# A change to a kernel

A Trainium2 kernel in Tile for eight cores. Each change is traced through the code before it is run; then its result is given, and at the end why.

## The inputs

From the reference program:

~~~python
D_MODEL = 1024
BATCH = 1
SEQ = 1024
DEPTH = 1
GRID_W = 64
D_MIX = D_MODEL
D_CONV = D_MIX // 2
D_ATTN = D_MIX - D_CONV
HEAD_DIM = 64
N_HEADS = D_ATTN // HEAD_DIM
CONV_WIDTH = 31
NA_ROWS = 8
NA_COLS = 16
D_FF = -(-8 * D_MODEL // (3 * 256)) * 256
D_IN = 2 * D_CONV + 3 * D_ATTN
EPS = 1e-6
kernel_name = "hybrid_conformer_conv_neighbourhood_attn_block"
_drawn_inputs = setup_float32
def setup_float32(seed: int = 0) -> dict:
    key = jax.random.key(0)
    ks = jax.random.split(key, 16)
    f32 = jnp.float32
    n = lambda k, shape, s: (jax.random.normal(k, shape, f32) * s).astype(f32)
    return {
        "x": n(ks[0], (BATCH, SEQ, D_MODEL), 1.0),
        "norm1_g": 1.0 + n(ks[1], (DEPTH, D_MODEL), 0.02),
        "w_in": n(ks[2], (DEPTH, D_MODEL, D_IN), D_MODEL ** -0.5),
        "q_norm_g": 1.0 + n(ks[3], (DEPTH, HEAD_DIM), 0.02),
        "k_norm_g": 1.0 + n(ks[4], (DEPTH, HEAD_DIM), 0.02),
        "rpb": n(ks[5], (DEPTH, N_HEADS, 2 * NA_ROWS - 1, 2 * NA_COLS - 1), 0.1),
        "dw_kernel": n(ks[6], (DEPTH, CONV_WIDTH, D_CONV), CONV_WIDTH ** -0.5),
        "dw_bias": n(ks[7], (DEPTH, D_CONV), 0.02),
        "conv_ln_g": 1.0 + n(ks[8], (DEPTH, D_CONV), 0.02),
        "conv_ln_b": n(ks[9], (DEPTH, D_CONV), 0.02),
        "w_out": n(ks[10], (DEPTH, D_MIX, D_MODEL), D_MIX ** -0.5),
        "norm2_g": 1.0 + n(ks[11], (DEPTH, D_MODEL), 0.02),
        "w_gate": n(ks[12], (DEPTH, D_MODEL, D_FF), D_MODEL ** -0.5),
        "w_up": n(ks[13], (DEPTH, D_MODEL, D_FF), D_MODEL ** -0.5),
        "w_down": n(ks[14], (DEPTH, D_FF, D_MODEL), D_FF ** -0.5),
    }
def setup_float32(seed=0):
    import zlib
    import numpy as np
    out = dict(_drawn_inputs(seed))
    spreads = {}
    factors = {'norm1_g': 5.151,
     'q_norm_g': 8.0,
     'k_norm_g': 8.0,
     'rpb': 5.783,
     'dw_bias': 11.391,
     'conv_ln_g': 19.796,
     'conv_ln_b': 19.197,
     'norm2_g': 4.093}
    for name, (base, spread) in spreads.items():
        noise = np.random.default_rng([zlib.crc32(name.encode()), seed]).standard_normal(out[name].shape)
        drawn = base * np.exp(spread * noise) if base else spread * noise
        out[name] = __import__('jax').numpy.asarray(drawn.astype(out[name].dtype))
    for name, factor in factors.items():
        out[name] = (out[name] * factor).astype(out[name].dtype)
    return out
def setup_inputs():
    return {k: jnp.asarray(v).astype(jnp.bfloat16) for k, v in setup_float32(0).items()}
~~~

## The kernel

This version passes the check below.

~~~python
import re
import ml_dtypes
import numpy as np
import concourse.bass as bass
from concourse import mybir
from concourse.libnrt import (
    PhysicalAddress,
    get_dma_mask_from_physical,
    logical_to_physical_core_id,
)
G = [list(range(8))]
BF = mybir.dt.bfloat16
F32 = mybir.dt.float32
ACT = mybir.ActivationFunctionType
ALU = mybir.AluOpType
AX = mybir.AxisListType
POOL = mybir.EngineType.Pool
SP = mybir.EngineType.SP
AE = mybir.EngineType.Activation
EPS = 1e-6
NEG = -1e30
def input_shard_spec():
    every = ("core_a", "core_b", "hbm")
    return {
        "rpb": (None, every, None, None),
        "dw_kernel": (None, None, every),
        "dw_bias": (None, every),
        "w_gate": (None, None, "hbm"),
        "w_up": (None, None, "hbm"),
        "w_down": (None, None, "hbm"),
    }
def phys(arm, r):
    lg = arm.logical
    return logical_to_physical_core_id(lg - lg % 8 + r, arm.node_id_4 & 1, trn_type="TRN2")
def route(arm, r):
    dst = phys(arm, r)
    pa = PhysicalAddress.from_phys(dst, node_id=arm.node_id_4)
    return dict(
        pid=pa.pnc,
        routing_id=arm.pa.rid,
        dma_engine_mask=get_dma_mask_from_physical(arm.pa.phys, dst),
    )
def n_inc(arm, src, dst):
    return bin(get_dma_mask_from_physical(phys(arm, src), phys(arm, dst))).count("1")
def bc(ap, dims):
    return bass.AP(tensor=ap.tensor, offset=ap.offset, ap=[list(ap.ap[0])] + [list(d) for d in dims])
ORDER = (
    "zag1a:P zqk1a:P zag0a:P zag1b:P zqk1b:P tg1:A U1:D zag0b:P qsq1:A pss1:P tg0:A zqk0a:P loadL:A U0:D "
    "zqk0b:P Ln1:A cv1_0:P qsq0:A cv1_1:P Ex1:A pss0:P Ln0:A k1:D cv1_2:P cv1_3:P Ex0:A q1:D cv0_0:P k0:D "
    "s7:P s6:P co1:A cv0_1:P sb7:D s4:P cv0_2:P p7:A sb6:D cv0_3:P q0:D p6:A s2:P rd7:D n7:P sb4:D xi0:P "
    "co0:A s5:P s1:P rd6:D T7:P sb2:D bc:P xi3:P p4:A s0:P sb5:D s3:P n6:P sb0:D zv0_0:P zv0_1:P p2:A "
    "sb3:D zv0_2:P zv0_3:P p5:A rd4:D rd2:D n2:P pb7:D on0:A T6:P pm:P sb1:D p0:A zv1_0:P zv1_1:P zv1_2:P "
    "n4:P rd5:D xc:D T4:P p1:A xq:D n5:P zv1_3:P pvv:P rd0:D p3:A pb4:D T2:P n0:P rd1:D T5:P on1:A lnv:D "
    "n1:D lnr:P rd3:D T0:P pb2:D v7:P loadS:A pb5:D T1:P pln:P n3:P pb0:D pb1:D v5:P yc0:D v0:P T3:P "
    "pb6:A yc1:D v1:P pb3:A v2:P yt0:D v6:P si0:A v4:P v3:P yt1:D sa1:A xi1:P sa0:D xi2:P xc01_1:P si1:A "
    "xc01_0:P xc01_3:P xc23_0:P ba:P xc23_3:P xc23_2:P xc01_2:P xc23_1:P xa0:P x2_0:A xa2:P x2_2:A xa1:P "
    "tr0:P h2_0:D xa3:P x2_1:A tr2:P h2_2:D tr1:P gu0:P h2_1:D x2_3:D gu2:P tr3:P h2_3:D gu1:P gu3:P "
).split()
BANKS = (
    "zag0:2 zqk0:3 qss0:0 pc0:0 zv0:0 po0:3 zag1:0 zqk1:1 qss1:0 pc1:2 zv1:2 po1:2 s0:7 pT0:3 s1:5 pT1:5 "
    "s2:3 pT2:0 s3:3 pT3:1 s4:2 pT4:5 s5:1 pT5:1 s6:4 pT6:7 s7:1 pT7:2 pm:3 pvv:3 pln:0 px0:4 ph0:4 px1:1 "
    "ph1:1 px2:0 ph2:0 px3:6 ph3:6 gu0:4 gu1:3 gu2:2 pw:4 pp:5 pb:4 xT0:6 xT1:7 pR2:1 gu3:0 gu4:4 gu5:3 "
    "gu6:2 gu7:0 gu8:4 gu9:3 gu10:2 pd0:5 pd1:6 pd2:5 pd3:6 pd4:5 "
).split()
def constants():
    ident = np.eye(128, dtype=np.float32)
    p = np.arange(128)
    jbig = (p[:, None] + np.arange(248)[None, :] == 183).astype(np.float32)
    blk = (p[:, None] // 64 == p[None, :] // 64).astype(np.float32)
    i2 = (p[:, None] % 64 == np.arange(64)[None, :]).astype(np.float32)
    qr, qc = p // 8, p % 8
    st = np.clip(qr - 4, 0, 8)
    kr = np.arange(16)
    row = np.where((kr[None] >= st[:, None]) & (kr[None] < st[:, None] + 8), 0.0, NEG)
    u = np.arange(24)
    col = np.where((u[None] >= qc[:, None]) & (u[None] <= qc[:, None] + 15), 0.0, NEG)
    rest = np.concatenate([jbig, blk, i2, row, col], axis=1).astype(np.float32)
    return ident.astype(ml_dtypes.bfloat16), rest.astype(ml_dtypes.bfloat16)
def kernel(tc, ins, outs):
    nc = tc.nc
    x, w_in, out = ins["x"][0], ins["w_in"][0], outs[0][0]
    c_ident, c_rest = constants()
    d_ident = nc.inline_tensor(c_ident, name="c_ident")
    d_rest = nc.inline_tensor(c_rest, name="c_rest")
    bank_of = dict(kv.split(":") for kv in BANKS)
    with tc.sbuf_pool(name="sb", bufs=1) as sb, tc.psum_pool(name="ps", bufs=1) as ps, \
            tc.sbuf_pool(name="wk", bufs=2) as wk:
        def T(shape, dt, name):
            return sb.tile(shape, dt, name=name)
        def PS(shape, dt, name):
            return ps.tile(shape, dt, name=name, tag="b" + bank_of[name])
        ident = T([128, 128], BF, "ident")
        rest = T([128, 248 + 128 + 64 + 16 + 24], BF, "rest")
        jbig, blk1 = rest[:, 0:248], rest[:, 248:376]
        i2, rowm, colm = rest[:, 376:440], rest[:, 440:456], rest[:, 456:480]
        xown = T([128, 1024], BF, "xown")
        xt = T([128, 1024], BF, "xt")
        win = T([128, 8, 5, 64], BF, "win")
        prg = T([8, 128], BF, "prg")
        prm = T([53, 128], BF, "prm")
        f2 = T([128, 24], BF, "f2")
        wo = T([128, 8, 1024], BF, "wo")
        wg = T([128, 8, 1408], BF, "wg")
        wu = T([128, 8, 1408], BF, "wu")
        wd = T([128, 22, 512], BF, "wd")
        ho = T([128, 2, 512], BF, "ho")
        hT = [T([128, 8, 512], BF, f"hT{i}") for i in range(2)]
        mixc = T([128, 4, 128], BF, "mixc")
        mixa = T([128, 4, 128], BF, "mixa")
        x2res = T([128, 2, 512], BF, "x2res")
        h2o = T([128, 8, 128], BF, "h2o")
        h2p = T([128, 8, 128], BF, "h2p")
        rp2 = T([128, 128], F32, "rp2")
        act = T([128, 11, 256], BF, "act")
        actp = T([128, 11, 256], BF, "actp")
        fin = T([128, 8, 1024], BF, "fin")
        ACTP = [(0, 4), (4, 8), (8, 11)]
        with tc.collective(
            replica_groups=G,
            shared_outs=[hT[0][:], hT[1][:], mixc[:], mixa[:], x2res[:], h2p[:], rp2[:], actp[:], fin[:]],
            sems=13,
        ) as cc:
            s_c, s_a, s_h, s_x, s_r = cc.sems[0:5]
            s_act = cc.sems[5:8]
            s_f = cc.sems[8:11]
            s_z = cc.sems[11:13]
            wiv = w_in.rearrange("(k p) (g n) -> p k g n", p=128, g=5)
            def ld(o, i):
                return nc.sync.dma_start(out=o, in_=i)
            def ldw(g):
                ld(win[:, :, g, :], wiv[:, :, g, bass.ds(pid * 64, 64)])
            xv = x.rearrange("(r cb c) d -> cb r c d", r=16, cb=8)
            for arm in tc.SwitchCoreId([SP], n=128):
                ld(xt[:], xv[arm.logical % 8])
            nc.scalar.dma_start(out=ident[:], in_=d_ident[:, :])
            nc.scalar.dma_start(out=prg[:], in_=ins["norm1_g"][0].rearrange("(k p) -> k p", p=128))
            nc.scalar.preload_act_table_set("natural_log_exp_and_others")
            pid = nc.sync.partition_id()
            for g in range(4):
                ldw(g)
            par = nc.sync.snap(pid % 2)
            opar = nc.sync.snap(1 - par)
            nc.vector.memset(prm[:], 0.0)
            nc.vector.memset(f2[:], 0.0)
            def ldq(o, i):
                return nc.gpsimd.dma_start(out=o, in_=i)
            rp = ins["rpb"][0, 0]
            ldq(prm[2 + 2:2 + 33, 0:64], ins["dw_kernel"][0])
            ldq(prm[2 + 1:2 + 32, 64:128], ins["dw_kernel"][0])
            ldq(rest[:], d_rest[:, :])
            ldq(f2[0:120, :], bass.AP(tensor=rp.tensor, offset=rp.offset, ap=[[31, 15], [1, 8], [1, 24]]))
            for h in range(2):
                ldq(prm[0:1, 64 * h:64 * h + 64], ins["q_norm_g" if h == 0 else "k_norm_g"][:, :])
            for h in range(2):
                ld(prm[1:2, 64 * h:64 * h + 64], ins["dw_bias"][:, :])
            ld(prm[36:44, :], ins["norm2_g"][0].rearrange("(k p) -> k p", p=128))
            for i, nm in enumerate(("conv_ln_g", "conv_ln_b")):
                ld(prm[44 + 4 * i:48 + 4 * i, :], ins[nm][0].rearrange("(r a p) -> a r p", r=8, a=4))
            wov = ins["w_out"][0].rearrange("(h r a p) n -> h a r p n", h=2, r=8, a=4)
            def ld_wo():
                nc.gpsimd.memset(win[0:1, 0, 4, 0:2], 0.0)
                nc.gpsimd.memset(wo[0:1, :, 0:2], 0.0)
                ldw(4)
                for h in range(2):
                    for a in range(4):
                        ld(wo[:, 4 * h + a, :], wov[h, a])
                ld(xown[:], x.rearrange("(p c) d -> c p d", c=8)[bass.ds(pid, 1)].squeeze(0))
            gv = ins["w_gate"][0].rearrange("(k p) n -> p k n", p=128)
            uv = ins["w_up"][0].rearrange("(k p) n -> p k n", p=128)
            FFC = [(0, 256), (256, 640), (640, 1024), (1024, 1408)]
            def ld_ff(c):
                lo, hi = FFC[c]
                ld(wg[:, :, lo:hi], gv[:, :, lo:hi])
                ld(wu[:, :, lo:hi], uv[:, :, lo:hi])
            def ld_ff_after(c):
                lo = FFC[c][0]
                nc.gpsimd.memset(wg[0:1, 0, lo:lo + 2], 0.0)
                nc.gpsimd.memset(wu[0:1, 0, lo:lo + 2], 0.0)
                ld_ff(c)
            epsb = T([128, 1], F32, "epsb")
            nc.vector.memset(epsb[:], EPS)
            identf = T([128, 128], F32, "identf")
            mhalf = T([128, 1], F32, "mhalf")
            nc.vector.memset(mhalf[:], -0.5)
            avg = T([128, 128], BF, "avg")
            nc.vector.memset(avg[:], 1.0 / 512)
            ones_v = T([128, 8, 128], BF, "ones_v")
            nc.vector.memset(ones_v[:, :, 64:128], 1.0)
            qT = T([128, 1024], BF, "qT")
            kT = T([128, 1024], BF, "kT")
            nc.vector.memset(qT[64:128, :], 0.0)
            nc.vector.memset(kT[64:128, :], 0.0)
            U = T([128, 528], BF, "U")
            nc.vector.memset(U[:, 0:8], 0.0)
            nc.vector.memset(U[:, 520:528], 0.0)
            gcol = T([128, 8], F32, "gcol")
            pcol = T([128, 53], F32, "pcol")
            ssq = T([128, 2], F32, "ssq")
            rx = T([128, 1], F32, "rx")
            gq = T([128, 1], F32, "gq")
            gk = T([128, 1], F32, "gk")
            M = T([128, 17, 2, 64], BF, "M")
            kp = T([128, 34], BF, "kp")
            bedge = T([128, 3, 128], BF, "bedge")
            bint = T([128, 3, 128], BF, "bint")
            def z_mm(pz, g, h, kh):
                for kk in range(4):
                    hv = hT[kh][:, :, 128 * kk:128 * kk + 128]
                    if g == 0:
                        rhs = hv.rearrange("p b (r c) -> p r b c", r=16)[:, 8 * h:8 * h + 8]
                        dst = pz[:].rearrange("p (r b c) -> p r b c", r=8, b=8)
                    else:
                        rhs = hv[:, 4 * h:4 * h + 4]
                        dst = pz[:].rearrange("p (a b) -> p a b", a=4)
                    nc.tensor.matmul(
                        dst, lhsT=win[:, 4 * kh + kk, g:g + 2, :].rearrange("p a b -> p (a b)"), rhs=rhs,
                        start=(kh == 0 and kk == 0), stop=(kh == 1 and kk == 3))
            tile = {}
            def psum(name, shape, dt=F32):
                if name not in tile:
                    tile[name] = PS(shape, dt, name)
                return tile[name]
            srca = T([64, 8, 128], BF, "srca")
            srcc = T([64, 8, 128], BF, "srcc")
            xc = T([128, 4, 128], BF, "xc")
            xq = T([128, 4, 128], BF, "xq")
            yc = T([128, 4, 128], F32, "yc")
            cs = T([128, 4, 128], BF, "cs")
            lnv = T([128, 1], F32, "lnv")
            lnr = T([128, 1], F32, "lnr")
            x2 = T([128, 1024], BF, "x2")
            def W(shape, dt, name, tag, bufs):
                if name not in tile:
                    tile[name] = wk.tile(shape, dt, name=name, tag=tag, bufs=bufs)
                return tile[name]
            def copy(eng, dst, src):
                if eng == "A":
                    nc.scalar.activation(dst, src, ACT.Copy)
                else:
                    nc.vector.tensor_copy(out=dst, in_=src)
            def op_zag(i, e, part):
                z_mm(psum(f"zag{i}", [128, 512]), 0, i, part)
            def op_zqk(i, e, part):
                z_mm(psum(f"zqk{i}", [128, 512]), 2, i, part)
            def op_tg(i, e):
                nc.scalar.activation(W([64, 512], F32, f"tg{i}", "tg", 2)[:], tile[f"zag{i}"][64:128, :], ACT.Tanh, scale=0.5)
            def op_U(i, e):
                tv = tile[f"tg{i}"][:].rearrange("p (m t) -> p t m", t=2)
                av = tile[f"zag{i}"][0:64, :].rearrange("p (m t) -> p t m", t=2)
                for t in range(2):
                    nc.vector.scalar_tensor_tensor(U[64 * t:64 * t + 64, 8 + 256 * i:264 + 256 * i], tv[:, t], 1.0,
                                                   av[:, t], ALU.add, ALU.mult)
            def op_loadL(i, e):
                nc.scalar.preload_act_table_set("natural_log_exp_and_others")
            def op_loadS(i, e):
                nc.scalar.preload_act_table_set("silu_and_others")
            def op_qsq(i, e):
                nc.scalar.activation(W([128, 512], BF, f"qsq{i}", "qsq", 2)[:], tile[f"zqk{i}"][:], ACT.Square)
            def op_pss(i, e):
                nc.tensor.matmul(psum(f"qss{i}", [128, 512])[:], lhsT=blk1, rhs=tile[f"qsq{i}"][:], start=True, stop=True)
            def op_Ln(i, e):
                nc.scalar.activation(W([128, 512], F32, f"qR{i}", "f512", 2)[:], tile[f"qss{i}"][:], ACT.Ln,
                                     scale=1.0 / 64, bias=epsb[:])
            def op_Ex(i, e):
                nc.scalar.activation(tile[f"qR{i}"][:], tile[f"qR{i}"][:], ACT.Exp, scale=-0.5)
            def qk_ap(i, dst, g, lo):
                nc.vector.scalar_tensor_tensor(dst[0:64, 512 * i:512 * i + 512], tile[f"zqk{i}"][lo:lo + 64, :],
                                               g[lo:lo + 64, :], tile[f"qR{i}"][lo:lo + 64, :], ALU.mult, ALU.mult)
            def op_q(i, e):
                qk_ap(i, qT, gq, 0)
            def op_k(i, e):
                qk_ap(i, kT, gk, 64)
            def op_zv(i, e, j):
                pv = psum(f"zv{i}", [128, 4, 64])
                for k in range(8):
                    nc.tensor.matmul(pv[:, j, :], lhsT=hT[k // 4][:, 4 * i + j, 128 * (k % 4):128 * (k % 4) + 128],
                                     rhs=win[:, k, 4, :], start=(k == 0), stop=(k == 7))
            def op_on(i, e):
                copy(e, ones_v[:, 4 * i:4 * i + 4, 0:64], tile[f"zv{i}"][:])
            TAPS = (0, 5, 9, 13, 17)
            def op_cv(i, e, c):
                pc = psum(f"pc{i}", [128, 256])
                for d in range(TAPS[c], TAPS[c + 1]):
                    nc.tensor.matmul(pc[:], lhsT=M[:, d].rearrange("p a b -> p (a b)"),
                                     rhs=U[:, d + 256 * i:d + 256 * i + 256], start=(d == 0), stop=(d == 16))
            def op_co(i, e):
                for t in range(2):
                    nc.scalar.activation(
                        srcc[:].rearrange("p (c t) m -> p t m c", t=2)[:, t, 64 * i:64 * i + 64],
                        tile[f"pc{i}"][64 * t:64 * t + 64, :].rearrange("p (m c) -> p m c", c=4),
                        ACT.Identity, bias=pcol[64 * t:64 * t + 64, 1:2])
            def send(dst, src, sem):
                inc = cc.remote_dma_broadcast_einops(
                    dst[:], src[:], remote_sem=sem, rearrange="R (a p) S t -> S (R p) a t", sizes=dict(a=4, p=16))
                cc.wait_inc(sem, inc, acquire=[dst[:]])
            def op_bc(i, e):
                send(mixc, srcc, s_c)
                ld_ff_after(1)
            def op_ba(i, e):
                send(mixa, srca, s_a)
                ld_ff_after(2)
            def keys(j):
                lo, hi = max(j - 1, 0), min(j + 2, 8)
                return lo, hi - lo
            def op_s(j, e):
                lo, n = keys(j)
                nc.tensor.matmul(psum(f"s{j}", [128, 384])[:, 0:128 * n], lhsT=qT[:, 128 * j:128 * j + 128],
                                 rhs=kT[:, 128 * lo:128 * (lo + n)], start=True, stop=True)
            SBUFS = 3 * [("sbias", 3)] + 2 * [("tg", 2)] + 2 * [("f512", 2)] + [("sbias", 3)]
            sb_done = []
            def op_sb(j, e):
                lo, n = keys(j)
                bt = bint[:] if 0 < j < 7 else (bedge[:, 1:3] if j == 0 else bedge[:, 0:2])
                nc.vector.tensor_tensor_reduce(
                    W([128, 384], F32, f"sb{j}", *SBUFS[len(sb_done)])[:, 0:128 * n], tile[f"s{j}"][:, 0:128 * n],
                    bt.rearrange("p a b -> p (a b)"), scale=-1.0, scalar=3e38, op0=ALU.add, op1=ALU.min,
                    accum_out=W([128, 1], F32, f"nm{j}", "nm", 8)[:])
                sb_done.append(j)
            def op_p(j, e):
                n = 128 * keys(j)[1]
                nc.scalar.activation(W([128, 384], BF, f"p{j}", "p", 8)[:, 0:n], tile[f"sb{j}"][:, 0:n], ACT.Exp,
                                     bias=tile[f"nm{j}"][:], scale=-1.0, accum_out=W([128, 1], F32, f"den{j}", "den", 8)[:])
            def op_rd(j, e):
                nc.vector.reciprocal(W([128, 1], F32, f"rd{j}", "rd", 8)[:], tile[f"den{j}"][:])
            def op_n(j, e):
                pv = tile[f"p{j}"][:, 0:128 * keys(j)[1]]
                (nc.gpsimd if e == "P" else nc.vector).tensor_scalar(pv, pv, tile[f"rd{j}"][:], 1.0, ALU.mult, ALU.mult)
            def op_T(j, e):
                pt = psum(f"pT{j}", [128, 3, 128], BF)
                for b in range(keys(j)[1]):
                    nc.tensor.transpose(pt[:, b, :], tile[f"p{j}"][:, 128 * b:128 * b + 128], ident[:])
            def op_pb(j, e):
                n = keys(j)[1]
                copy(e, W([128, 3, 128], BF, f"ptb{j}", "ptb", 6)[:, 0:n], tile[f"pT{j}"][:, 0:n])
            def op_v(j, e):
                lo, n = keys(j)
                po = psum(f"po{j // 4}", [128, 4, 128])
                for b in range(n):
                    nc.tensor.matmul(po[:, j % 4, :], lhsT=ones_v[:, lo + b, :], rhs=tile[f"ptb{j}"][:, b, :],
                                     start=(b == 0), stop=(b == n - 1))
            def op_sa(i, e):
                copy(e, srca[:].rearrange("p c (r b) -> p b r c", b=8)[:, 4 * i:4 * i + 4],
                     tile[f"po{i}"][0:64].rearrange("p b (r c) -> p b r c", c=8))
            def op_pm(i, e):
                pm = psum("pm", [128, 128])
                for a in range(4):
                    nc.tensor.matmul(pm[:], lhsT=avg[:], rhs=mixc[:, a, :], start=(a == 0), stop=(a == 3))
            def op_xc(i, e):
                nc.vector.tensor_tensor(xc[:], mixc[:], bc(tile["pm"][:], [(0, 4), (1, 128)]), ALU.subtract)
            def op_xq(i, e):
                nc.vector.tensor_tensor(xq[:], xc[:], xc[:], ALU.mult)
            def op_pvv(i, e):
                pvv = psum("pvv", [128, 1])
                for a in range(4):
                    nc.tensor.matmul(pvv[:], lhsT=xq[:, a, :], rhs=avg[:, 0:1], start=(a == 0), stop=(a == 3))
            def op_lnv(i, e):
                nc.vector.tensor_scalar(lnv[:], tile["pvv"][:], EPS, None, ALU.add)
            def op_lnr(i, e):
                nc.gpsimd.tensor_tensor(lnr[:], lnv[:], mhalf[:], ALU.pow)
            def op_pln(i, e):
                nc.tensor.matmul(psum("pln", [128, 128])[:], lhsT=bc(lnr[:], [(0, 128)]), rhs=identf[:], start=True, stop=True)
            def op_yc(i, e):
                hs = slice(2 * i, 2 * i + 2)
                nc.vector.tensor_tensor(yc[:, hs], xc[:, hs], bc(tile["pln"][:], [(0, 2), (1, 128)]), ALU.mult)
            def op_yt(i, e):
                for a in range(2 * i, 2 * i + 2):
                    nc.vector.tensor_scalar(yc[:, a], yc[:, a], pcol[:, 44 + a:45 + a], pcol[:, 48 + a:49 + a],
                                            ALU.mult, ALU.add)
            def op_si(i, e):
                hs = slice(2 * i, 2 * i + 2)
                nc.scalar.activation(cs[:, hs], yc[:, hs], ACT.Silu)
            def op_xi(q, e):
                nc.tensor.matmul(psum(f"px{q}", [128, 256])[:], lhsT=ident[:], rhs=xown[:, 256 * q:256 * q + 256],
                                 start=True, stop=False)
            done_w = {q: 0 for q in range(4)}
            def wout(q, cols):
                for c in cols:
                    done_w[q] += 1
                    nc.tensor.matmul(tile[f"px{q}"][:], lhsT=cs[:, c, :] if c < 4 else mixa[:, c - 4, :],
                                     rhs=wo[:, c, 256 * q:256 * q + 256], start=False, stop=(done_w[q] == 8))
            def op_xc01_(q, e):
                wout(q, (0, 1))
            def op_xc23_(q, e):
                wout(q, (2, 3))
            def op_xa(q, e):
                wout(q, (4, 5, 6, 7))
            def op_x2_(q, e):
                copy(e, x2[:, 256 * q:256 * q + 256], tile[f"px{q}"][:])
            def op_tr(q, e):
                ph = psum(f"ph{q}", [128, 2, 128], BF)
                for k in range(2):
                    nc.tensor.transpose(ph[:, k, :], x2[:, 256 * q + 128 * k:256 * q + 128 * k + 128], ident[:])
            def op_h2_(q, e):
                nc.vector.tensor_tensor(h2o[:, 2 * q:2 * q + 2], tile[f"ph{q}"][:],
                                        bc(pcol[:, 36 + 2 * q:38 + 2 * q], [(1, 2), (0, 128)]), ALU.mult)
            gu_done = []
            def up(b, s, hh, ks=range(8), first=True, last=True):
                pgu = psum(f"gu{b}", [128, 2, 2, 128])
                whole = first and last
                for w, wt in enumerate((wg, wu)):
                    for k in ks:
                        nc.tensor.matmul(pgu[:, w, s, :], lhsT=wt[:, k, 128 * b:128 * b + 128], rhs=hh[:, k, :],
                                         start=(first and k == ks[0] and (whole or w == 0)),
                                         stop=(last and k == ks[-1] and (whole or w == 1)))
            def op_gu(q, e):
                for b in range(3):
                    up(b, 0, h2o, range(2 * q, 2 * q + 2), first=not gu_done, last=len(gu_done) == 3)
                gu_done.append(q)
            def win_scale(eng, g0, g1):
                for k in range(8):
                    eng.tensor_scalar(win[:, k, g0:g1], win[:, k, g0:g1], gcol[:, k:k + 1], 1.0, ALU.mult, ALU.mult)
            ENG = mybir.EngineType
            OPS = {k: v for k, v in locals().items() if k.startswith("op_")}
            with tc.manual_schedule(engines={ENG.PE, ENG.Activation, ENG.DVE, ENG.Pool, ENG.SP}):
                pw = PS([128, 128], F32, "pw")
                def warm(n):
                    for _ in range(n):
                        nc.tensor.matmul(pw[:], lhsT=avg[:], rhs=avg[:], start=True, stop=True)
                warm(22)
                pp = PS([128, 64], BF, "pp")
                xs = T([128, 1024], BF, "xs")
                nc.scalar.activation(xs[:, 0:512], xt[:, 0:512], ACT.Square, accum_out=ssq[:, 0:1])
                nc.vector.scalar_tensor_tensor(xs[:, 512:1024], xt[:, 512:1024], 1.0, xt[:, 512:1024],
                                               ALU.mult, ALU.mult, accum_out=ssq[:, 1:2])
                nc.vector.tensor_scalar(ssq[:, 1:2], ssq[:, 1:2], 1.0 / 1024, EPS, ALU.mult, ALU.add)
                nc.scalar.activation(rx[:], ssq[:, 0:1], ACT.Ln, bias=ssq[:, 1:2], scale=1.0 / 1024)
                nc.scalar.activation(rx[:], rx[:], ACT.Exp, scale=-0.5)
                nc.scalar.preload_act_table_set("exp_and_others")
                nc.tensor.transpose(pp[:, 56:64], prg[:, :], ident[0:8, 0:8])
                nc.vector.tensor_copy(out=gcol[:], in_=pp[:, 56:64])
                warm(14)
                for i in range(2):
                    nc.vector.tensor_scalar(xs[:, 512 * i:512 * i + 512], xt[:, 512 * i:512 * i + 512], rx[:], 1.0,
                                            ALU.mult, ALU.mult)
                for i in range(2):
                    pt = PS([128, 4, 128], BF, f"xT{i}")
                    for k in range(4):
                        nc.tensor.transpose(pt[:, k, :], xs[:, 512 * i + 128 * k:512 * i + 128 * k + 128], ident[:])
                    nc.vector.tensor_copy(out=ho[:, i, :], in_=pt[:].rearrange("p a b -> p (a b)"))
                    inc = cc.remote_dma_broadcast_einops(hT[i][:], ho[:, i, :], remote_sem=s_z[i], repeat="R p f -> S p R f")
                    cc.wait_inc(s_z[i], inc, acquire=[hT[i][:]])
                ld_wo()
                ld_ff(0)
                win_scale(nc.vector, 0, 2)
                win_scale(nc.vector, 2, 4)
                warm(40)
                nc.tensor.transpose(pp[:, 0:53], prm[:, :], ident[0:53, 0:53])
                nc.vector.tensor_copy(out=pcol[:], in_=pp[:, 0:53])
                nc.vector.tensor_scalar(gq[:], pcol[:, 0:1], 0.125, None, ALU.mult)
                nc.vector.tensor_copy(out=gk[:], in_=pcol[:, 0:1])
                nc.gpsimd.tensor_scalar(kp[:], pcol[:, 2:36], 0.5, 1.0, ALU.mult, ALU.mult)
                for t in range(2):
                    kv = kp[:].rearrange("p (d t) -> p d t", t=2)[:, :, 1 - t]
                    nc.gpsimd.tensor_tensor(
                        M[:, :, t, :], bc(i2, [(0, 17), (1, 64)]),
                        bc(kv, [(2, 17), (0, 64)]), ALU.mult)
                win_scale(nc.gpsimd, 4, 5)
                nc.gpsimd.tensor_copy(out=identf[:], in_=ident[:])
                warm(8)
                pb = PS([128, 16, 24], F32, "pb")
                for kr in range(16):
                    nc.tensor.matmul(pb[:, kr, :], lhsT=jbig[:, 120 - 8 * kr:248 - 8 * kr], rhs=f2[:], start=True, stop=True)
                for b in range(3):
                    nc.vector.tensor_tensor(
                        bedge[:, b, :].rearrange("p (r c) -> p r c", r=16),
                        pb[:, :, 8 * b:8 * b + 8], bc(rowm, [(1, 16), (0, 8)]), ALU.add)
                for b in range(3):
                    nc.vector.tensor_tensor(
                        bint[:, b, :].rearrange("p (r c) -> p r c", r=16),
                        bedge[:, b, :].rearrange("p (r c) -> p r c", r=16),
                        bc(colm[:, 8 * b:8 * b + 8], [(0, 16), (1, 8)]), ALU.add)
                for entry in ORDER:
                    m = re.fullmatch(r"([A-Za-z]+(?:2_|01_|23_)?)(\d*)(a|b|_\d)?:(.)", entry)
                    name, idx, part, eng = m.groups()
                    args = () if part is None else ({"a": 0, "b": 1}.get(part, None) if part in "ab" else int(part[1:]),)
                    OPS["op_" + name](int(idx) if idx else None, eng, *args)
                dv = ins["w_down"][0].rearrange("(h k p) n -> h p k n", h=2, p=128)
                ssq2 = T([128, 2], F32, "ssq2")
                def sq2(i):
                    sq = wk.tile([128, 512], BF, name=f"x2sq{i}", tag="qsq")
                    nc.scalar.activation(sq[:], x2[:, 512 * i:512 * i + 512], ACT.Square, accum_out=ssq2[:, i:i + 1])
                sq2(0)
                sq2(1)
                ss = T([128, 1], F32, "ss")
                nc.vector.tensor_tensor(ss[:], ssq2[:, 0:1], ssq2[:, 1:2], ALU.add)
                r2l = T([128, 1], F32, "r2l")
                nc.vector.tensor_scalar(r2l[:], ss[:], 1.0 / 1024, EPS, ALU.mult, ALU.add)
                r2 = T([128, 1], BF, "r2")
                nc.gpsimd.tensor_tensor(r2[:], r2l[:], mhalf[:], ALU.pow)
                RR = T([128, 256], F32, "RR")
                for arm in tc.SwitchCoreId([POOL], n=128):
                    me = arm.logical % 8
                    p_, o_ = me & 1, me ^ 1
                    cc.remote_dma(h2p[:], h2o[:], remote_sem=s_h, **route(arm, o_))
                    cc.remote_dma(x2res[:, 0, :], x2[:, 512 * p_:512 * p_ + 512], remote_sem=s_x, **route(arm, me))
                    cc.remote_dma(x2res[:, 1, :], x2[:, 512 - 512 * p_:1024 - 512 * p_], remote_sem=s_x, **route(arm, o_))
                cc.wait_inc(s_h, 16, acquire=[h2p[:]])
                cc.wait_inc(s_x, 32, acquire=[x2res[:]])
                pR2 = PS([128, 128], F32, "pR2")
                nc.tensor.matmul(pR2[:], lhsT=bc(r2[:], [(0, 128)]), rhs=ident[:], start=True, stop=True)
                nc.scalar.activation(RR[:, 0:128], pR2[:], ACT.Copy)
                for arm in tc.SwitchCoreId([POOL], n=128):
                    me = arm.logical % 8
                    cc.remote_dma(rp2[:], RR[:, 0:128], remote_sem=s_r, **route(arm, me ^ 1))
                cc.wait_inc(s_r, 16, acquire=[rp2[:]])
                ld_ff_after(3)
                nc.gpsimd.memset(wd[0:1, 0, 0:2], 0.0)
                nc.gpsimd.memset(wd[0:1, 11, 0:2], 0.0)
                ld(wd[:, 0:11, :], dv[bass.ds(par, 1)].squeeze(0))
                ld(wd[:, 11:22, :], dv[bass.ds(opar, 1)].squeeze(0))
                up(3, 0, h2o)
                nc.vector.tensor_copy(out=RR[:, 128:256], in_=rp2[:])
                def act_block(b):
                    gr = wk.tile([128, 256], F32, name=f"gr{b}", tag="gr")
                    nc.vector.tensor_tensor(gr[:], tile[f"gu{b}"][:, 0].rearrange("p a b -> p (a b)"), RR[:], ALU.mult)
                    nc.scalar.activation(gr[:], gr[:], ACT.Silu)
                    ur = wk.tile([128, 256], F32, name=f"ur{b}", tag="ur")
                    nc.vector.tensor_tensor(ur[:], tile[f"gu{b}"][:, 1].rearrange("p a b -> p (a b)"), RR[:], ALU.mult)
                    nc.vector.tensor_tensor(act[:, b, :], ur[:], gr[:], ALU.mult)
                for ci, (b0, b1) in enumerate(ACTP):
                    for b in range(b0, b1):
                        if f"gu{b}" not in tile:
                            up(b, 0, h2o)
                        up(b, 1, h2p)
                        act_block(b)
                    for arm in tc.SwitchCoreId([POOL], n=128):
                        me = arm.logical % 8
                        cc.remote_dma(actp[:, b0:b1, :], act[:, b0:b1, :], remote_sem=s_act[ci], **route(arm, me ^ 1))
                    cc.wait_inc(s_act[ci], 16, acquire=[actp[:, b0:b1, :]])
                res = T([128, 2, 512], BF, "res")
                ov = out.rearrange("(p j) d -> p j d", j=8)
                for f, (s, c0, c1) in enumerate(((0, 0, 512), (1, 0, 256), (1, 256, 512))):
                    pd = PS([128, c1 - c0], F32, f"pd{f}")
                    for b in range(22):
                        src = act[:, b, 128 * s:128 * s + 128] if b < 11 else actp[:, b - 11, 128 - 128 * s:256 - 128 * s]
                        nc.tensor.matmul(pd[:], lhsT=src, rhs=wd[:, b, c0:c1], start=(b == 0), stop=(b == 21))
                    nc.vector.tensor_tensor(res[:, s, c0:c1], pd[:], x2res[:, s, c0:c1], ALU.add)
                    for arm in tc.SwitchCoreId([POOL, SP], n=128):
                        me = arm.logical % 8
                        o = 512 * (me & 1)
                        if me != 0:
                            cc.remote_dma(fin[:, me ^ s, o + c0:o + c1], res[:, s, c0:c1],
                                          remote_sem=s_f[f], **route(arm, 0))
                        else:
                            nc.sync.dma_start(out=ov[:, s, c0:c1], in_=res[:, s, c0:c1])
                            view = [fin[:, r ^ s, 512 * (r & 1) + c0:512 * (r & 1) + c1] for r in range(1, 8)]
                            cc.wait_inc(s_f[f], sum(n_inc(arm, r, 0) for r in range(1, 8)), acquire=view)
                            for js, cl in ((slice(2 + s, 8, 2), 0), (slice(1 - s, 8, 2), 512)):
                                nc.sync.dma_start(out=ov[:, js, cl + c0:cl + c1], in_=fin[:, js, cl + c0:cl + c1])
~~~

## The check

Each version is built for the chip and then run in the instruction-level simulator with its race detector on. The run must end, and the outputs must be finite and agree with the reference within bounds. A version can fail by a data race, a semaphore race, a deadlock, NaN or inf, wrong values, a read of memory that it has not written, or a refusal by the build. The simulator fills memory that was never written with NaN and refuses most reads of bytes that still belong to an earlier tile. Tile gives a tile its slot at its first write; tiles of one tag take their slots in the order in which the code first writes them, while other ready work may be reordered; a deadlock over slots is found when the kernel is built.

## Change 1, to the kernel above

~~~diff
--- before.py
+++ after.py
@@ -45,22 +45,23 @@
 def bc(ap, dims):
     return bass.AP(tensor=ap.tensor, offset=ap.offset, ap=[list(ap.ap[0])] + [list(d) for d in dims])
 ORDER = (
-    "zag1a:P zqk1a:P zag0a:P zag1b:P zqk1b:P tg1:A U1:D zag0b:P qsq1:A pss1:P tg0:A zqk0a:P loadL:A U0:D "
-    "zqk0b:P Ln1:A cv1_0:P qsq0:A cv1_1:P Ex1:A pss0:P Ln0:A k1:D cv1_2:P cv1_3:P Ex0:A q1:D cv0_0:P k0:D "
-    "s7:P s6:P co1:A cv0_1:P sb7:D s4:P cv0_2:P p7:A sb6:D cv0_3:P q0:D p6:A s2:P rd7:D n7:P sb4:D xi0:P "
-    "co0:A s5:P s1:P rd6:D T7:P sb2:D bc:P xi3:P p4:A s0:P sb5:D s3:P n6:P sb0:D zv0_0:P zv0_1:P p2:A "
-    "sb3:D zv0_2:P zv0_3:P p5:A rd4:D rd2:D n2:P pb7:D on0:A T6:P pm:P sb1:D p0:A zv1_0:P zv1_1:P zv1_2:P "
-    "n4:P rd5:D xc:D T4:P p1:A xq:D n5:P zv1_3:P pvv:P rd0:D p3:A pb4:D T2:P n0:P rd1:D T5:P on1:A lnv:D "
-    "n1:D lnr:P rd3:D T0:P pb2:D v7:P loadS:A pb5:D T1:P pln:P n3:P pb0:D pb1:D v5:P yc0:D v0:P T3:P "
-    "pb6:A yc1:D v1:P pb3:A v2:P yt0:D v6:P si0:A v4:P v3:P yt1:D sa1:A xi1:P sa0:D xi2:P xc01_1:P si1:A "
-    "xc01_0:P xc01_3:P xc23_0:P ba:P xc23_3:P xc23_2:P xc01_2:P xc23_1:P xa0:P x2_0:A xa2:P x2_2:A xa1:P "
-    "tr0:P h2_0:D xa3:P x2_1:A tr2:P h2_2:D tr1:P gu0:P h2_1:D x2_3:D gu2:P tr3:P h2_3:D gu1:P gu3:P "
+    "zag1_0:P zqk1_0:P zag0_0:P zag0_1:P zag1_1:P zqk1_1:P zag1_2:P zag0_2:P zqk1_2:P zqk1_3:P zag0_3:P "
+    "qsq1:A zag1_3:P tg0:A tg1:A pss1:P U0:D zqk0_0:P loadL:A U1:D zqk0_1:P zqk0_2:P zqk0_3:P Ln1:A "
+    "cv0_0:P qsq0:A cv0_1:P Ex1:A pss0:P q1:D cv0_2:P cv0_3:P Ln0:A k1:D Ex0:A k0:D cv1_0:P co0:A s6:P "
+    "s5:P sb6:D cv1_1:P s4:P p6:A sb5:D cv1_2:P q0:D cv1_3:P p5:A s0:P rd6:D s2:P n6:P co1:A sb4:D s3:P "
+    "rd5:D sb0:D s1:P sb3:D p4:A bc:P xi1:P xi0:P sb1:D xi3:P zv0_0:P zv0_1:P zv0_2:P p0:A n5:P rd4:D "
+    "p1:A T5:P sb2:D n4:P pb5:D T6:P pb6:D p2:A zv0_3:P pm:P T4:P rd1:D n1:P rd0:D xc:D p3:A s7:P zv1_0:P "
+    "zv1_1:P rd2:D pb4:A xq:D zv1_2:P n2:P rd3:D zv1_3:P on0:A pvv:P sb7:D T1:P on1:A lnv:D lnr:P T2:P "
+    "p7:A v4:P n3:D T3:P pb1:D pb2:D loadS:A rd7:D v6:P pb3:D pln:P n7:D v5:P n0:P yc1:D T0:P T7:P yc0:D "
+    "pb7:A v2:P yt1:D v1:P pb0:A v3:P si1:A xi2:P v7:P yt0:D sa1:D v0:P sa0:A xc23_2:P xc23_1:P si0:A "
+    "ba:P xc23_0:P xc01_2:P xc01_1:P xc23_3:P xc01_0:P xc01_3:P xa3:P xa0:P x2_3:D xa1:P x2_0:D tr3:P "
+    "xa2:P x2_1:A h2_3:D tr0:P tr1:P h2_0:D gu3:P h2_1:D gu0:P x2_2:D tr2:P gu1:P h2_2:D gu2:P "
 ).split()
 BANKS = (
-    "zag0:2 zqk0:3 qss0:0 pc0:0 zv0:0 po0:3 zag1:0 zqk1:1 qss1:0 pc1:2 zv1:2 po1:2 s0:7 pT0:3 s1:5 pT1:5 "
-    "s2:3 pT2:0 s3:3 pT3:1 s4:2 pT4:5 s5:1 pT5:1 s6:4 pT6:7 s7:1 pT7:2 pm:3 pvv:3 pln:0 px0:4 ph0:4 px1:1 "
-    "ph1:1 px2:0 ph2:0 px3:6 ph3:6 gu0:4 gu1:3 gu2:2 pw:4 pp:5 pb:4 xT0:6 xT1:7 pR2:1 gu3:0 gu4:4 gu5:3 "
-    "gu6:2 gu7:0 gu8:4 gu9:3 gu10:2 pd0:5 pd1:6 pd2:5 pd3:6 pd4:5 "
+    "zag0:2 zqk0:4 qss0:3 pc0:0 zv0:3 po0:5 zag1:0 zqk1:1 qss1:3 pc1:3 zv1:7 po1:7 s0:4 pT0:2 s1:5 pT1:1 "
+    "s2:2 pT2:3 s3:1 pT3:2 s4:0 pT4:1 s5:2 pT5:1 s6:1 pT6:5 s7:5 pT7:3 pm:2 pvv:2 pln:1 px0:6 ph0:6 px1:0 "
+    "ph1:0 px2:1 ph2:1 px3:4 ph3:4 gu0:4 gu1:5 gu2:7 pw:3 pp:5 pb:3 xT0:6 xT1:7 pR2:1 gu3:0 gu4:4 gu5:5 "
+    "gu6:7 gu7:0 gu8:4 gu9:5 gu10:7 pd0:2 pd1:3 pd2:2 pd3:3 pd4:2 "
 ).split()
 def constants():
     ident = np.eye(128, dtype=np.float32)
@@ -103,8 +104,8 @@
         wg = T([128, 8, 1408], BF, "wg")
         wu = T([128, 8, 1408], BF, "wu")
         wd = T([128, 22, 512], BF, "wd")
-        ho = T([128, 2, 512], BF, "ho")
-        hT = [T([128, 8, 512], BF, f"hT{i}") for i in range(2)]
+        ho = T([128, 4, 256], BF, "ho")
+        hT = [T([128, 8, 256], BF, f"hT{i}") for i in range(4)]
         mixc = T([128, 4, 128], BF, "mixc")
         mixa = T([128, 4, 128], BF, "mixa")
         x2res = T([128, 2, 512], BF, "x2res")
@@ -117,13 +118,13 @@
         ACTP = [(0, 4), (4, 8), (8, 11)]
         with tc.collective(
             replica_groups=G,
-            shared_outs=[hT[0][:], hT[1][:], mixc[:], mixa[:], x2res[:], h2p[:], rp2[:], actp[:], fin[:]],
-            sems=13,
+            shared_outs=[hT[0][:], hT[1][:], hT[2][:], hT[3][:], mixc[:], mixa[:], x2res[:], h2p[:], rp2[:], actp[:], fin[:]],
+            sems=15,
         ) as cc:
             s_c, s_a, s_h, s_x, s_r = cc.sems[0:5]
             s_act = cc.sems[5:8]
             s_f = cc.sems[8:11]
-            s_z = cc.sems[11:13]
+            s_z = cc.sems[11:15]
             wiv = w_in.rearrange("(k p) (g n) -> p k g n", p=128, g=5)
             def ld(o, i):
                 return nc.sync.dma_start(out=o, in_=i)
@@ -203,9 +204,9 @@
             kp = T([128, 34], BF, "kp")
             bedge = T([128, 3, 128], BF, "bedge")
             bint = T([128, 3, 128], BF, "bint")
-            def z_mm(pz, g, h, kh):
-                for kk in range(4):
-                    hv = hT[kh][:, :, 128 * kk:128 * kk + 128]
+            def z_mm(pz, g, h, kq):
+                for kk in range(2):
+                    hv = hT[kq][:, :, 128 * kk:128 * kk + 128]
                     if g == 0:
                         rhs = hv.rearrange("p b (r c) -> p r b c", r=16)[:, 8 * h:8 * h + 8]
                         dst = pz[:].rearrange("p (r b c) -> p r b c", r=8, b=8)
@@ -213,8 +214,8 @@
                         rhs = hv[:, 4 * h:4 * h + 4]
                         dst = pz[:].rearrange("p (a b) -> p a b", a=4)
                     nc.tensor.matmul(
-                        dst, lhsT=win[:, 4 * kh + kk, g:g + 2, :].rearrange("p a b -> p (a b)"), rhs=rhs,
-                        start=(kh == 0 and kk == 0), stop=(kh == 1 and kk == 3))
+                        dst, lhsT=win[:, 2 * kq + kk, g:g + 2, :].rearrange("p a b -> p (a b)"), rhs=rhs,
+                        start=(kq == 0 and kk == 0), stop=(kq == 3 and kk == 1))
             tile = {}
             def psum(name, shape, dt=F32):
                 if name not in tile:
@@ -273,7 +274,7 @@
             def op_zv(i, e, j):
                 pv = psum(f"zv{i}", [128, 4, 64])
                 for k in range(8):
-                    nc.tensor.matmul(pv[:, j, :], lhsT=hT[k // 4][:, 4 * i + j, 128 * (k % 4):128 * (k % 4) + 128],
+                    nc.tensor.matmul(pv[:, j, :], lhsT=hT[k // 2][:, 4 * i + j, 128 * (k % 2):128 * (k % 2) + 128],
                                      rhs=win[:, k, 4, :], start=(k == 0), stop=(k == 7))
             def op_on(i, e):
                 copy(e, ones_v[:, 4 * i:4 * i + 4, 0:64], tile[f"zv{i}"][:])
@@ -406,8 +407,8 @@
                 for b in range(3):
                     up(b, 0, h2o, range(2 * q, 2 * q + 2), first=not gu_done, last=len(gu_done) == 3)
                 gu_done.append(q)
-            def win_scale(eng, g0, g1):
-                for k in range(8):
+            def win_scale(eng, g0, g1, k0=0, k1=8):
+                for k in range(k0, k1):
                     eng.tensor_scalar(win[:, k, g0:g1], win[:, k, g0:g1], gcol[:, k:k + 1], 1.0, ALU.mult, ALU.mult)
             ENG = mybir.EngineType
             OPS = {k: v for k, v in locals().items() if k.startswith("op_")}
@@ -429,25 +430,29 @@
                 nc.tensor.transpose(pp[:, 56:64], prg[:, :], ident[0:8, 0:8])
                 nc.vector.tensor_copy(out=gcol[:], in_=pp[:, 56:64])
                 warm(14)
-                for i in range(2):
-                    nc.vector.tensor_scalar(xs[:, 512 * i:512 * i + 512], xt[:, 512 * i:512 * i + 512], rx[:], 1.0,
-                                            ALU.mult, ALU.mult)
-                for i in range(2):
-                    pt = PS([128, 4, 128], BF, f"xT{i}")
-                    for k in range(4):
-                        nc.tensor.transpose(pt[:, k, :], xs[:, 512 * i + 128 * k:512 * i + 128 * k + 128], ident[:])
-                    nc.vector.tensor_copy(out=ho[:, i, :], in_=pt[:].rearrange("p a b -> p (a b)"))
+                for lo, hi in ((0, 256), (256, 512), (512, 1024)):
+                    nc.vector.tensor_scalar(xs[:, lo:hi], xt[:, lo:hi], rx[:], 1.0, ALU.mult, ALU.mult)
+                xT = [PS([128, 4, 128], BF, f"xT{i}") for i in range(2)]
+                for k in range(8):
+                    nc.tensor.transpose(xT[k // 4][:, k % 4, :], xs[:, 128 * k:128 * k + 128], ident[:])
+                for i in range(4):
+                    nc.vector.tensor_copy(out=ho[:, i, :], in_=xT[i // 2][:, 2 * (i % 2):2 * (i % 2) + 2].rearrange("p a b -> p (a b)"))
                     inc = cc.remote_dma_broadcast_einops(hT[i][:], ho[:, i, :], remote_sem=s_z[i], repeat="R p f -> S p R f")
                     cc.wait_inc(s_z[i], inc, acquire=[hT[i][:]])
                 ld_wo()
                 ld_ff(0)
-                win_scale(nc.vector, 0, 2)
-                win_scale(nc.vector, 2, 4)
-                warm(40)
+                warm(8)
+                pb = PS([128, 16, 24], F32, "pb")
+                for kr in range(16):
+                    nc.tensor.matmul(pb[:, kr, :], lhsT=jbig[:, 120 - 8 * kr:248 - 8 * kr], rhs=f2[:], start=True, stop=True)
+                warm(9)
                 nc.tensor.transpose(pp[:, 0:53], prm[:, :], ident[0:53, 0:53])
+                win_scale(nc.vector, 0, 4, 0, 4)
                 nc.vector.tensor_copy(out=pcol[:], in_=pp[:, 0:53])
+                win_scale(nc.vector, 0, 4, 4, 8)
                 nc.vector.tensor_scalar(gq[:], pcol[:, 0:1], 0.125, None, ALU.mult)
                 nc.vector.tensor_copy(out=gk[:], in_=pcol[:, 0:1])
+                warm(8)
                 nc.gpsimd.tensor_scalar(kp[:], pcol[:, 2:36], 0.5, 1.0, ALU.mult, ALU.mult)
                 for t in range(2):
                     kv = kp[:].rearrange("p (d t) -> p d t", t=2)[:, :, 1 - t]
@@ -456,10 +461,6 @@
                         bc(kv, [(2, 17), (0, 64)]), ALU.mult)
                 win_scale(nc.gpsimd, 4, 5)
                 nc.gpsimd.tensor_copy(out=identf[:], in_=ident[:])
-                warm(8)
-                pb = PS([128, 16, 24], F32, "pb")
-                for kr in range(16):
-                    nc.tensor.matmul(pb[:, kr, :], lhsT=jbig[:, 120 - 8 * kr:248 - 8 * kr], rhs=f2[:], start=True, stop=True)
                 for b in range(3):
                     nc.vector.tensor_tensor(
                         bedge[:, b, :].rearrange("p (r c) -> p r c", r=16),
@@ -470,9 +471,9 @@
                         bedge[:, b, :].rearrange("p (r c) -> p r c", r=16),
                         bc(colm[:, 8 * b:8 * b + 8], [(0, 16), (1, 8)]), ALU.add)
                 for entry in ORDER:
-                    m = re.fullmatch(r"([A-Za-z]+(?:2_|01_|23_)?)(\d*)(a|b|_\d)?:(.)", entry)
+                    m = re.fullmatch(r"([A-Za-z]+(?:2_|01_|23_)?)(\d*)(_\d)?:(.)", entry)
                     name, idx, part, eng = m.groups()
-                    args = () if part is None else ({"a": 0, "b": 1}.get(part, None) if part in "ab" else int(part[1:]),)
+                    args = () if part is None else (int(part[1:]),)
                     OPS["op_" + name](int(idx) if idx else None, eng, *args)
                 dv = ins["w_down"][0].rearrange("(h k p) n -> h p k n", h=2, p=128)
                 ssq2 = T([128, 2], F32, "ssq2")
~~~

### Trace

1. The diff in order.
- `ORDER`: the z ops go from halves `a`/`b` to quarters `_0`..`_3`, and the attention and convolution ops are reordered.
- `BANKS`: nearly every bank is reassigned. Among them, `pw` and `pb` go from 4 to 3, `pp` stays at 5, and `xT0` and `xT1` stay at 6 and 7.
- `ho` becomes [128, 4, 256], and `hT` becomes four tiles of [128, 8, 256].
- `shared_outs` lists four hT tiles, `sems=15`, and `s_z = cc.sems[11:15]`.
- `z_mm` takes `kq` with two k-steps. `op_zv` indexes `hT[k // 2]`.
- `win_scale` gains `k0` and `k1`.
- In the prologue there are three scaling slices of xs, eight transposes and four broadcasts.
- The `pb` matmuls move up between `warm(8)` and `warm(9)`, and a further `warm(8)` follows after `gk`. The old `warm(40)` and the old `warm(8)` plus `pb` block go.
- The regex loses `a|b`.

2. Parsing of `ORDER`. `zag1_0:P` gives name `zag`, idx `1`, part `_0`. For `x2_3:D` the greedy `[A-Za-z]+` takes `x`, then `2_`, then idx 3. `xc23_2` gives `xc23_` and 2. `cv0_3` passes 3. All names match, so this closes.

3. Quarter indices. For `kq`=0, `kk`=0, win row 0 is used with start true. For `kq`=2, `kk`=1, row 5 is used with no flags. For `kq`=3, `kk`=1, row 7 is used with stop true. `zag1` is written _0,_1,_2,_3 in that order, and `zag0`, `zqk1` and `zqk0` likewise. In `op_zv`, k=7 reads `hT[3]` columns 128:256, inside 256. The transposes fill `xT[k // 4][:, k % 4]`. `ho` index 3 copies `xT[1][:, 2:4]`, which is k = 6 and 7, matching win rows 6 and 7.

4. Semaphores. `cc.sems[11:15]` gives four, and 15 are requested. Each broadcast increments its own `s_z[i]`, and each wait acquires its own `hT[i]`. Is any count shared between quarters? No, the four are distinct. The SBUF sizes of `hT` and `ho` do not change.

5. Column scaling. `win_scale(nc.vector, 0, 4, 0, 4)` and `(…, 4, 8)` together cover k=0..7 for g 0..3, once each. `gcol` is written earlier on DVE. Group 4 is still scaled on Pool. This closes.

6. Convolution edge. `cv0_3` reads `U[:, d:d+256]` up to d=16, columns to 272, past U0's end at 264. `U1:D` stands before `cv0_0:P`, so columns 264:272 have their writer. This closes.

7. Banks inside the `ORDER` part; each tag has one slot (`bufs=1`).
- Bank 0: zag1 (last read U1), pc0 (co0), s4 (sb4), px1. In the text co0 stands before s4, and sb4 before xi1.
- Bank 1: zqk1 (k1), s6 (sb6), s3 (sb3), pT5 (pb5), pT4 (pb4), pT1 (pb1), pln (yc0), px2. Each reader precedes the next writer.
- Bank 2: zag0 (U0), s5 (sb5), s2 (sb2), pm (xc), pvv (lnv), pT3 (pb3), pT0. All are in order.
- Bank 3: qss1 (Ln1), qss0 (Ln0), pc1 (co1), zv0 (on0), pT2 (pb2), pT7. All are in order.
- Bank 4: zqk0 (q0), s0 (sb0), px3. Bank 5: s1 (sb1), pT6 (pb6), s7 (sb7), po0 at v2. Bank 7: zv1 (on1), po1 at v4.
- In the tail, gu0, gu1 and gu2 follow h2_3, sa0 and sa1. This part closes.

8. SBUF scratch. `op_sb` runs in the order 6, 5, 4, 0, 3, 1, 2, 7. The first three use `sbias`; sb0 and sb3 use `tg` after U0 and U1; sb1 and sb2 use `f512` after k1 and k0; sb7 takes sb6's slot after p6. No reader stands after the next writer.

9. Banks in the prologue. `pw = PS([128, 128], F32, "pw")` has tag `b3`. `pb = PS([128, 16, 24], F32, "pb")` also has tag `b3`. The accesses on PE, in code order, are:
- `warm(22)` and `warm(14)` write pw, which takes the single slot of b3 at its first matmul;
- the eight transposes into xT;
- `warm(8)` writes pw;
- 16 matmuls `nc.tensor.matmul(pb[:, kr, :], …)`, the first of which (kr=0) asks for b3's slot;
- `warm(9)` writes pw again;
- the transpose of `prm` into pp;
- `warm(8)` writes pw again;
- then the ops of `ORDER`.

In the former code `pw` and `pb` shared bank 4, but the last `warm(8)` stood immediately before `pb` and no warm followed.

10. Can pb's first write get the slot? The slot of `b3` is free only after pw is released, and that release depends on all of pw's accessors. Those include the nine matmuls of `warm(9)` and the eight after `gk`. `warm` closes over the one `pw` object, so no second tile is made for the later calls. The release therefore waits for 17 matmuls that PE issues after the kr=0 matmul of pb, while that matmul waits for the release. PE cannot reach `warm(9)` while it waits at kr=0.

11. Could reordering break the cycle by moving the later warms ahead of pb? The code stands inside `with tc.manual_schedule(engines={ENG.PE, …})`, which names PE, so its order is the written one. Could the two tiles lie side by side in a bank? pb takes 16·24·4 = 1536 bytes and pw 512 bytes, 2048 together, but they are two tiles of one tag with one buffer, and the Trainium skill does not say anything that would merge them. The slot is one and its owner is pw. The cycle is closed on PE alone and needs no particular timing.

12. Other effects near it. With pb never written, `bedge`, `bint` and every later op stay behind the same point. pp in bank 5 is separate: its last read, the copy to `pcol`, precedes s1, so that tag closes.

13. Weighing. The quarter split, semaphores, scratch tags and the bank map in `ORDER` all hold. The one fault is pw used after pb on the shared single-slot tag `b3`, certain on every schedule because PE's order is fixed. The forecast is that the build finds a deadlock over the slot before any value is computed.

Verdict before the run: it deadlocks (chance of passing: 4 in 100).

### Result

The version deadlocked.

~~~text
concourse.bass_interp.DeadlockException: Deadlock detected!
Tile pb_414 (needed by I-415, InstMatmult from kernel.py::447) is waiting for a slot of tag 'b3' of pool 'ps' (bufs=1); all of that tag's slots are held by pw_320.
If the tiles on a line above must be live at the same time, raise bufs= for their tag or give some of them another tag.
Core 0, ins I-416, InstMatmult from kernel.py::447 deadlocked waiting for instruction I-415, InstMatmult from kernel.py::447 to start in instruction I-416
Core 0, ins I-417, InstMatmult from kernel.py::447 deadlocked waiting for instruction I-415, InstMatmult from kernel.py::447 to start in instruction I-417
Core 0, ins I-419, InstMatmult from kernel.py::447 deadlocked waiting for instruction I-417, InstMatmult from kernels/tile_own_8
~~~

## Trying a fix

Steps 9 to 11 found this fault: I-415 is the kr=0 matmul, pb_414 its tile, pw_320 the holder of `b3`. A repair can give pb a slot not owned by pw; bank 4 is unused until `zqk0_0`.

~~~diff
--- before.py
+++ after.py
@@ -61,5 +61,5 @@
     "zag0:2 zqk0:4 qss0:3 pc0:0 zv0:3 po0:5 zag1:0 zqk1:1 qss1:3 pc1:3 zv1:7 po1:7 s0:4 pT0:2 s1:5 pT1:1 "
     "s2:2 pT2:3 s3:1 pT3:2 s4:0 pT4:1 s5:2 pT5:1 s6:1 pT6:5 s7:5 pT7:3 pm:2 pvv:2 pln:1 px0:6 ph0:6 px1:0 "
-    "ph1:0 px2:1 ph2:1 px3:4 ph3:4 gu0:4 gu1:5 gu2:7 pw:3 pp:5 pb:3 xT0:6 xT1:7 pR2:1 gu3:0 gu4:4 gu5:5 "
+    "ph1:0 px2:1 ph2:1 px3:4 ph3:4 gu0:4 gu1:5 gu2:7 pw:3 pp:5 pb:4 xT0:6 xT1:7 pR2:1 gu3:0 gu4:4 gu5:5 "
     "gu6:7 gu7:0 gu8:4 gu9:5 gu10:7 pd0:2 pd1:3 pd2:2 pd3:3 pd4:2 "
 ).split()
~~~

`pb` now owns `b4`, and every `warm` call still writes `pw` in `b3` before `pss1` needs that bank. The new wait is zqk0's first write on the three `bedge` additions, which stand before all ORDER work on DVE and need nothing from it, so no cycle forms. The 1536 bytes fit one bank. The remaining risk is a fault in the reordered ops that the build stop hid; their slot chains and readers check out in the printed order. Chance of passing: 90 in 100.

The patched version passed the check.

The build now completes and the check passes, which bears out the cause and the forecast; the patched version was not run on a chip. The patch cures the fault: `pb` and `pw` no longer share a slot, and the change's order of ops stays as written. Bank 7 looks open too, between the `ho` copies out of `xT1` and `zv1_0`.

## Why change 1 failed

A pool with `bufs=1` whose tiles pass no `bufs=` of their own, as `ps` here, gives each tag one slot, and a tile keeps it until all of its accessors are done; the rule comes from Tile's slot rules and the code's tags. `manual_schedule` names `ENG.PE`, so no later warm can pass `pb`'s matmuls. The former kernel also put both tiles in one bank, 4. There the last `warm(8)` stood just before `pb` and no warm came after it.

On a chip. The build stops while the instructions are being ordered, so no program exists and nothing reaches a chip.

The trace in hindsight. The forecast before the first run was right. Steps 9 to 11 decided it, and the patched version, which differs from the failing one only in `pb`'s bank, passes.

Step 1 is false in "nearly every bank is reassigned": 46 of the 61 entries change and 15 stay.

Step 8 names "after k1 and k0", but the last reader of `qR0` is `q0`. It stands before `sb2` in `ORDER`, so the step's conclusion holds.

Step 9's list of PE accesses leaves out the transpose of `prg` into `pp`, between `warm(22)` and `warm(14)`. It does not touch `b3`, so the conclusion holds.

Step 7 leaves out bank 6, where `xT0` is read long before `xi0`. The trace named no second fault, and the patched version's run showed none.

To carry over. When the first write of a tile is moved under a manual schedule, list every access written after it to any earlier tile that shares its single-slot tag. A helper such as `warm` that keeps writing one old tile holds that slot until its last call.
